# A change to a kernel

A Trainium2 kernel in Tile for eight cores. Each change is traced through the code before it is run; then its result is given, and at the end why.

## The inputs

From the reference program:

~~~python
D_MODEL = 1024
BATCH = 1
SEQ = 1024
DEPTH = 1
SB_HEADS = 8
SB_HEAD_DIM = 64
SB_WIDTH = SB_HEADS * SB_HEAD_DIM
Q_BLOCK = 128
ML_HEADS = 4
ML_HEAD_DIM = 128
ML_WIDTH = ML_HEADS * ML_HEAD_DIM
ML_CHUNK = 64
CONV_WIDTH = 4
N_BRANCH = 2
SPLIT_SIZES = (SB_WIDTH, SB_WIDTH, SB_WIDTH, SB_WIDTH,
               ML_WIDTH, ML_WIDTH, ML_WIDTH, ML_WIDTH, ML_WIDTH,
               ML_HEADS, ML_HEADS, D_MODEL, D_MODEL)
IN_COLS = 4 * SB_WIDTH + 5 * ML_WIDTH + 2 * ML_HEADS + N_BRANCH * D_MODEL
F_GATE_OFFSET = 4 * SB_WIDTH + 5 * ML_WIDTH + ML_HEADS
DEEPNORM_ALPHA = (2.0 * DEPTH) ** 0.25
DEEPNORM_BETA = (8.0 * DEPTH) ** -0.25
LN_EPS = 1e-5
kernel_name = "hybrid_stickbreak_mlstm_deepnorm_adaln"
_drawn_inputs = setup_float32
def setup_float32(seed: int = 0) -> dict:
    key = jax.random.key(0)
    ks = jax.random.split(key, 14)
    D = D_MODEL
    nrm = lambda k, shape: jax.random.normal(k, shape, jnp.float32)
    x = nrm(ks[0], (BATCH, SEQ, D))
    c = nrm(ks[1], (BATCH, D))
    w_ada = nrm(ks[2], (DEPTH, D, 3 * D)) * (0.1 * D ** -0.5)
    b_ada = 0.01 * nrm(ks[3], (DEPTH, 3 * D))
    w_in = nrm(ks[4], (DEPTH, D, IN_COLS)) * D ** -0.5
    b_in = 0.02 * nrm(ks[5], (DEPTH, IN_COLS))
    b_in = b_in.at[:, F_GATE_OFFSET:F_GATE_OFFSET + ML_HEADS].add(
        jnp.linspace(3.0, 6.0, ML_HEADS, dtype=jnp.float32))
    conv_w = nrm(ks[6], (DEPTH, CONV_WIDTH, 2 * ML_WIDTH)) * CONV_WIDTH ** -0.5
    conv_b = 0.02 * nrm(ks[7], (DEPTH, 2 * ML_WIDTH))
    ml_norm_g = 1.0 + 0.02 * nrm(ks[8], (DEPTH, ML_WIDTH))
    w_sb_proj = nrm(ks[9], (DEPTH, SB_WIDTH, D)) * (SB_WIDTH ** -0.5 * DEEPNORM_BETA)
    w_ml_proj = nrm(ks[10], (DEPTH, ML_WIDTH, D)) * (ML_WIDTH ** -0.5 * DEEPNORM_BETA)
    w_out = nrm(ks[11], (DEPTH, D, D)) * (D ** -0.5 * DEEPNORM_BETA)
    ln_g = 1.0 + 0.02 * nrm(ks[12], (DEPTH, D))
    ln_b = 0.02 * nrm(ks[13], (DEPTH, D))
    return {"x": x, "c": c, "w_ada": w_ada, "b_ada": b_ada, "w_in": w_in, "b_in": b_in,
            "conv_w": conv_w, "conv_b": conv_b, "ml_norm_g": ml_norm_g,
            "w_sb_proj": w_sb_proj, "w_ml_proj": w_ml_proj, "w_out": w_out,
            "ln_g": ln_g, "ln_b": ln_b}
def setup_float32(seed=0):
    import zlib
    import numpy as np
    out = dict(_drawn_inputs(seed))
    spreads = {}
    factors = {'b_ada': 8.0, 'conv_b': 8.0, 'ml_norm_g': 8.0, 'ln_g': 2.89, 'ln_b': 2.747}
    for name, (base, spread) in spreads.items():
        noise = np.random.default_rng([zlib.crc32(name.encode()), seed]).standard_normal(out[name].shape)
        drawn = base * np.exp(spread * noise) if base else spread * noise
        out[name] = __import__('jax').numpy.asarray(drawn.astype(out[name].dtype))
    for name, factor in factors.items():
        out[name] = (out[name] * factor).astype(out[name].dtype)
    return out
def setup_inputs():
    return {k: jnp.asarray(v).astype(jnp.bfloat16) for k, v in setup_float32(0).items()}
~~~

## The kernel

This version passes the check below.

~~~python
import concourse.bass as bass
from concourse import mybir
from concourse import libnrt
from concourse.replica_groups import get_dma_mask_from_physical, logical_to_physical_core_id
BF = mybir.dt.bfloat16
F32 = mybir.dt.float32
AF = mybir.ActivationFunctionType
OP = mybir.AluOpType
ALL8 = ("core_a", "core_b", "hbm")
G8 = [list(range(8))]
ALPHA = 2.0 ** 0.25
ALPHA_HI = 1.1875
EPS = 1e-5
QK_SCALE = 128.0 ** -0.5 / 4.0
def input_shard_spec():
    return {
        "w_ada": (None, None, ALL8),
        "b_ada": (None, ALL8),
    }
def kernel(tc, ins, outs):
    nc = tc.nc
    x, c, w_ada, b_ada, w_in, b_in = (ins[k] for k in ("x", "c", "w_ada", "b_ada", "w_in", "b_in"))
    conv_w, conv_b, ml_g = ins["conv_w"], ins["conv_b"], ins["ml_norm_g"]
    w_sb, w_ml, w_out, ln_g, ln_b = (ins[k] for k in ("w_sb_proj", "w_ml_proj", "w_out", "ln_g", "ln_b"))
    out = outs[0]
    NOSYNC = mybir.DependencyInfo(mybir.DependencyClass.NoSync, mybir.DependencyReason.DATA)
    SYNC = mybir.DependencyInfo(mybir.DependencyClass.Sync, mybir.DependencyReason.DATA)
    with (
        tc.sbuf_pool(name="sb", bufs=1) as sb,
        tc.sbuf_pool(name="rot", bufs=2) as rot,
        tc.sbuf_pool(name="rot4", bufs=4) as rot4,
        tc.psum_pool(name="psc", bufs=3) as psc,
        tc.psum_pool(name="pmm", bufs=3) as pmm,
        tc.psum_pool(name="pacc", bufs=2) as pacc,
    ):
        V, S, P, T, Q = nc.vector, nc.scalar, nc.gpsimd, nc.tensor, nc.sync
        def sc_(shape=(128, 512), dt=F32):
            return psc.tile(list(shape), dt, name="sc")
        def mm(shape=(128, 512), dt=F32):
            return pmm.tile(list(shape), dt, name="mm")
        def acc(shape=(128, 512), dt=F32):
            return pacc.tile(list(shape), dt, name="acc")
        def rsqrt_newton(v, eps, shape):
            I32 = mybir.dt.int32
            y = rot.tile(shape, F32, name="nwy")
            a = rot.tile(shape, F32, name="nwa")
            V.tensor_scalar(v, v, eps, None, OP.add)
            V.tensor_scalar(y[:].bitcast(I32), v.bitcast(I32), 1, None, OP.arith_shift_right)
            V.tensor_scalar(y[:].bitcast(I32), y[:].bitcast(I32), -1.0, 1597463007.0, OP.mult, OP.add)
            for it in range(3):
                V.tensor_tensor(a[:], y[:], y[:], OP.mult)
                V.scalar_tensor_tensor(a[:], a[:], -0.5, v, OP.mult, OP.mult)
                V.scalar_tensor_tensor(v if it == 2 else y[:], a[:], 1.5, y[:], OP.add, OP.mult)
        ccol = sb.tile([128, 8], BF, name="ccol")
        Q.dma_start(out=ccol[:], in_=c[0].rearrange("(p k) -> p k", k=8))
        ada = sb.tile([128, 8, 384], BF, name="ada", tag="ada")
        Q.dma_start(out=ada[:], in_=w_ada[0].rearrange("(p k) n -> p k n", k=8))
        bada = sb.tile([128, 3], BF, name="bada")
        Q.dma_start(out=bada[:], in_=b_ada[0].rearrange("(i p) -> p i", p=128))
        xs = sb.tile([128, 8, 1024], BF, name="xs")
        xv = x[0].rearrange("(t p) d -> p t d", p=128)
        xld = []
        def xload(lo, hi):
            xld.append(Q.dma_start(out=xs[:, :, 128 * lo:128 * hi], in_=xv[:, :, 128 * lo:128 * hi]))
        xload(0, 2)
        pidq = Q.partition_id()
        pidv = V.partition_id()
        pidt = T.partition_id()
        hq = pidq // 2
        wv_in = w_in[0].rearrange("(k p) n -> p k n", p=128)
        wqk = sb.tile([128, 8, 128], BF, name="wqk", tag="wqk")
        wzv = sb.tile([128, 8, 128], BF, name="wzv")
        wtm = sb.tile([128, 8, 130], BF, name="wtm")
        wmk = sb.tile([128, 8, 128], BF, name="wmk", tag="wmk")
        wmq = sb.tile([128, 8, 128], BF, name="wmq", tag="wmq")
        wmo = sb.tile([128, 8, 128], BF, name="wmo", tag="wmo")
        wmz = sb.tile([128, 8, 128], BF, name="wmz", tag="wmz")
        wgs = sb.tile([128, 8, 128], BF, name="wgs")
        wgm = sb.tile([128, 8, 128], BF, name="wgm")
        def wload(dst, off, n):
            Q.dma_start(out=dst, in_=wv_in[:, :, bass.ds(off, n)])
        wload(wqk[:, :, 0:64], pidq * 64, 64)
        wload(wqk[:, :, 64:128], pidq * 64 + 512, 64)
        xload(2, 4)
        xload(4, 6)
        xload(6, 8)
        NA, NBB = 9, 13
        NB = NA + NBB
        browa = sb.tile([NA, 128], BF, name="browa")
        V.memset(browa[:], 0.0)
        browb = sb.tile([NBB, 128], BF, name="browb")
        bi = b_in[0]
        sbb = bi[0:2048].rearrange("(r n) -> r n", r=4)[:, bass.ds(pidq * 64, 64)]
        Q.dma_start(out=browa[0:1, 0:128].rearrange("o (r n) -> o r n", r=2), in_=sbb[0:2, :].unsqueeze(0))
        Q.dma_start(out=browa[2:7, :], in_=bi[2048:4608].rearrange("(r n) -> r n", r=5)[:, bass.ds(hq * 128, 128)])
        Q.dma_start(out=browa[7:9, 0:1], in_=bi[4608:4616].rearrange("(r h) -> r h", r=2)[:, bass.ds(hq, 1)])
        Q.dma_start(out=browa[1:2, 0:64], in_=sbb[3:4, :])
        Q.dma_start(out=browa[1:2, 64:128], in_=sbb[2:3, :])
        wload(wtm[:, :, 0:128], hq * 128 + 3072, 128)
        wload(wtm[:, :, 128:129], hq + 4608, 1)
        wload(wtm[:, :, 129:130], hq + 4612, 1)
        wload(wmk[:], hq * 128 + 2560, 128)
        wload(wzv[:, :, 0:64], pidq * 64 + 1536, 64)
        wload(wzv[:, :, 64:128], pidq * 64 + 1024, 64)
        Q.dma_start(out=browb[0:2, :], in_=bi[4616:6664].rearrange("(r n) -> r n", r=2)[:, bass.ds(pidq * 128, 128)])
        Q.dma_start(out=browb[2:4, :], in_=conv_b[0].rearrange("(r n) -> r n", r=2)[:, bass.ds(hq * 128, 128)])
        for r in range(2):
            Q.dma_start(out=browb[4 + 4 * r:8 + 4 * r, :], in_=conv_w[0][:, bass.ds(hq * 128 + 512 * r, 128)])
        Q.dma_start(out=browb[12:13, :], in_=ml_g[0][bass.ds(hq * 128, 128)].unsqueeze(0))
        wload(wmq[:], hq * 128 + 2048, 128)
        wload(wmo[:], hq * 128 + 3584, 128)
        wload(wmz[:], hq * 128 + 4096, 128)
        wload(wgm[:], pidq * 128 + 5640, 128)
        wload(wgs[:], pidq * 128 + 4616, 128)
        wsb = sb.tile([128, 4, 1024], BF, name="wsb")
        wml = sb.tile([128, 4, 1024], BF, name="wml")
        wo = sb.tile([128, 8, 1024], BF, name="wo")
        Q.dma_start(out=wo[:], in_=w_out[0].rearrange("(k p) n -> p k n", p=128))
        Q.dma_start(out=wml[:], in_=w_ml[0].rearrange("(k p) n -> p k n", p=128))
        for r in range(8):
            Q.dma_start(
                out=wsb[16 * r:16 * r + 16, :, :],
                in_=w_sb[0][64 * r:64 * r + 64, :].rearrange("(g q) n -> q g n", q=16),
            )
        lngb = sb.tile([128, 1024], BF, name="lngb")
        lnbb = sb.tile([128, 1024], BF, name="lnbb")
        xo = sb.tile([128, 1024], BF, name="xo")
        Q.dma_start(out=xo[:], in_=x[0][bass.ds(pidq * 128, 128), :])
        Q.dma_start(out=lngb[:], in_=ln_g[0].partition_broadcast(128))
        Q.dma_start(out=lnbb[:], in_=ln_b[0].partition_broadcast(128))
        ident = sb.tile([128, 128], BF, name="ident")
        V.memset(ident[:], 0.0)
        P.affine_select(out=ident[:], in_=ident[:], compare_op=OP.not_equal, fill=1.0, base=0, pattern=[[-1, 128]], channel_multiplier=1)
        zt = sb.tile([128, 512], BF, name="zt")
        V.memset(zt[:], 0.0)
        def warm(n):
            w = acc()
            for _ in range(n):
                T.matmul(w[:], lhsT=zt[:, 0:128], rhs=zt[:], start=True, stop=True, skip_group_check=True)
        warm(10)
        cth = sb.tile([128, 8], F32, name="cth")
        S.activation(cth[:], ccol[:], AF.Tanh, scale=0.5)
        sc = sb.tile([128, 8], BF, name="silu_c")
        V.scalar_tensor_tensor(sc[:], cth[:], 1.0, ccol[:], OP.add, OP.mult)
        mps = acc()
        for i in range(3):
            for k in range(8):
                T.matmul(mps[:, i:i + 1], lhsT=ada[:, k, 128 * i:128 * i + 128], rhs=sc[:, k:k + 1], start=(k == 0), stop=(k == 7))
        warm(3)
        mown = sb.tile([128, 3], F32, name="mown")
        mo = V.scalar_tensor_tensor(mown[:], mps[:, 0:3], 0.5, bada[:], OP.mult, OP.add)
        for ld in xld[1:2]:
            tc.add_manual_dep(ld.ins, mo.ins.name, SYNC, reason="load order")
        mall = sb.tile([128, 8, 3], F32, name="mall")
        with tc.collective(replica_groups=G8, shared_outs=[mall[:]], sems=1, stream="m") as cc:
            cc.remote_dma_broadcast_einops(mall[:], mown[:], remote_sem=cc.sems[0], repeat="R p i -> S p R i")
            cc.wait_inc(cc.sems[0], 16, acquire=[mall[:]])
        modc = mall[:].rearrange("p r i -> p (r i)")
        onep = sb.tile([128, 16], F32, name="onep")
        V.tensor_scalar(onep[:], modc[:, 8:24], 1.0, None, OP.add)
        HW = 1152
        hT = sb.tile([128, 8, HW], BF, name="hT")
        V.memset(hT[:, :, 0:3], 0.0)
        V.memset(hT[:, :, 1027:HW], 0.0)
        kTa = sb.tile([104, 1024], BF, name="kTa")
        qTa = sb.tile([104, 1024], BF, name="qTa")
        def qk(k):
            for hf in range(2):
                r = T.matmul(qkp[hf][:], lhsT=wqk[:, k, :], rhs=hT[:, k, 3 + 512 * hf:515 + 512 * hf], start=(k == 0), stop=(k == 7), skip_group_check=True)
            return r
        def ev_v(k, lo, hi, tp):
            return V.tensor_scalar(hT[:, k, 3 + lo:3 + hi], tp[:, lo:hi], onep[:, k:k + 1], modc[:, k:k + 1], OP.mult, OP.add)
        def ev_s(k, lo, hi, tp):
            return S.activation(hT[:, k, 3 + lo:3 + hi], tp[:, lo:hi], AF.Identity, bias=modc[:, k:k + 1], scale=onep[:, k:k + 1])
        for k in range(8):
            if k == 6:
                qkp = [sc_(), mm()]
                for kk in range(6):
                    qk(kk)
            tp = (mm if k % 2 else sc_)((128, 1024), BF)
            for t in range(8):
                last_tp = T.transpose(tp[:, 128 * t:128 * t + 128], xs[:, t, 128 * k:128 * k + 128], ident[:])
            if k in (1, 3):
                warm(3)
            if k == 7:
                last_ev = ev_v(k, 512, 1024, tp)
                last_es = ev_s(k, 0, 512, tp)
                dsp = sb.tile([128, 1], F32, name="dsp")
                i_ = S.activation(dsp[:], onep[:, 0:1], AF.Softplus)
                tc.add_manual_dep(i_.ins, last_es.ins.name, NOSYNC, reason="table order")
            elif k % 2:
                ev_v(k, 0, 1024, tp)
            else:
                ev_s(k, 0, 1024, tp)
        qk(6)
        last_qk = qk(7)
        identf = sb.tile([128, 128], F32, name="identf")
        V.memset(identf[:], 0.0)
        P.affine_select(out=identf[:], in_=identf[:], compare_op=OP.not_equal, fill=1.0, base=0, pattern=[[-1, 128]], channel_multiplier=1)
        negmask = sb.tile([128, 128], BF, name="negmask")
        V.memset(negmask[:], 0.0)
        P.affine_select(out=negmask[:], in_=negmask[:], compare_op=OP.is_gt, fill=-30000.0, base=0, pattern=[[1, 128]], channel_multiplier=-1)
        negtri = sb.tile([128, 128], BF, name="negtri")
        V.memset(negtri[:], -1.0)
        P.affine_select(out=negtri[:], in_=negtri[:], compare_op=OP.is_ge, fill=0.0, base=0, pattern=[[-1, 128]], channel_multiplier=1)
        triinc = sb.tile([128, 128], F32, name="triinc")
        V.memset(triinc[:], 1.0)
        P.affine_select(out=triinc[:], in_=triinc[:], compare_op=OP.is_ge, fill=0.0, base=0, pattern=[[1, 128]], channel_multiplier=-1)
        mlmask = sb.tile([128, 128], F32, name="mlmask")
        V.memset(mlmask[:], 0.0)
        P.affine_select(out=mlmask[:], in_=mlmask[:], compare_op=OP.is_ge, fill=-1e30, base=0, pattern=[[1, 128]], channel_multiplier=-1)
        onesf = sb.tile([128, 128], F32, name="onesf")
        V.memset(onesf[:], 1.0)
        onesb = sb.tile([128, 128], BF, name="onesb")
        V.memset(onesb[:], 1.0)
        selT = sb.tile([128, 64], BF, name="selT")
        V.memset(selT[:], 0.0)
        V.memset(selT[:, 0:64:9], 1.0)
        sele = sb.tile([8, 2, 4], F32, name="sele")
        V.memset(sele[:], 0.0)
        P.affine_select(out=sele[:], in_=sele[:], compare_op=OP.not_equal, fill=1.0, base=0, pattern=[[-1, 2], [-2, 4]], channel_multiplier=1)
        sel8 = sb.tile([8, 1024], BF, name="sel8")
        V.memset(sel8[:], -1.0)
        P.affine_select(out=sel8[:], in_=sel8[:], compare_op=OP.is_gt, fill=0.0, base=0, pattern=[[-1, 8], [0, 128]], channel_multiplier=1)
        aid = sb.tile([128, 2, 128], BF, name="aid")
        V.tensor_scalar(aid[:, 0, :], ident[:], ALPHA_HI, None, OP.mult)
        V.tensor_scalar(aid[:, 1, :], ident[:], ALPHA - ALPHA_HI, None, OP.mult)
        epsc = sb.tile([128, 1], F32, name="epsc")
        V.memset(epsc[:], EPS)
        par = sb.tile([128, 2], F32, name="par")
        V.memset(par[:, 0:1], 0.0)
        V.memset(par[:, 1:2], 1.0)
        flag = sb.tile([128, 1], F32, name="flag")
        V.tensor_copy(flag[:], par[:, bass.ds(pidv % 2, 1)])
        bc = sb.tile([128, NB], F32, name="bc")
        bch = sb.tile([128, NB], F32, name="bch")
        bps = acc((128, NA), BF)
        tpa = T.transpose(bps[:], browa[:], ident[0:NA, 0:NA])
        bcp = V.tensor_copy(bc[:, 0:NA], bps[:])
        tc.add_manual_dep(bcp.ins, last_ev.ins.name, NOSYNC, reason="after h")
        tc.add_manual_dep(tpa.ins, last_tp.ins.name, NOSYNC, reason="after h")
        V.tensor_scalar(bch[:, 0:NA], bc[:, 0:NA], 0.5, None, OP.mult)
        b8 = sb.tile([128, 1], F32, name="b8")
        V.tensor_scalar(b8[:], bc[:, 0:1], 0.125, None, OP.mult)
        for hf in range(2):
            cols = slice(512 * hf, 512 * hf + 512)
            last_qe = V.tensor_scalar(kTa[0:64, cols], qkp[hf][64:128, :], bc[64:128, 0:1], None, OP.add)
            i_ = S.activation(qTa[0:64, cols], qkp[hf][0:64, :], AF.Identity, bias=b8[0:64, :], scale=0.125)
        P.memset(kTa[64:104, :], 0.0)
        P.memset(qTa[64:104, :], 0.0)
        P.tensor_copy(kTa[64:72, :], sel8[:])
        P.tensor_copy(kTa[96:104, :], sel8[:])
        diag = sb.tile([128, 8, 128], BF, name="diag")
        vps = acc()
        for r, w0, w in ((4, 0, 128), (7, 128, 1), (8, 129, 1)):
            i_ = T.matmul(vps[:, w0:w0 + w], lhsT=ident[0:NA, r:r + 1].to_broadcast([NA, 128]), rhs=browa[:, 0:w], start=True, stop=True)
            tc.add_manual_dep(i_.ins, last_qk.ins.name, NOSYNC, reason="after q, k")
        vrow = sb.tile([128, 130], F32, name="vrow")
        V.tensor_copy(vrow[:], vps[:, 0:130])
        bps2 = acc((128, NBB), BF)
        i_ = T.transpose(bps2[:], browb[:], ident[0:NBB, 0:NBB])
        tc.add_manual_dep(i_.ins, last_qk.ins.name, NOSYNC, reason="after q, k")
        i_ = V.tensor_copy(bc[:, NA:NB], bps2[:])
        tc.add_manual_dep(i_.ins, last_qe.ins.name, NOSYNC, reason="after q, k")
        V.tensor_scalar(bch[:, NA:NB], bc[:, NA:NB], 0.5, None, OP.mult)
        g1b = sb.tile([128, 1024], BF, name="g1b", tag="ada")
        dgs = sb.tile([128, 8, 128], BF, name="dgs")
        for i in range(8):
            P.tensor_scalar(dgs[:, i, :], ident[:], onep[:, 8 + i:9 + i], None, OP.mult)
        for hf in range(2):
            gps = acc()
            for i in range(4):
                dg = dgs[:, 4 * hf + i, :]
                i_ = T.matmul(gps[:, 128 * i:128 * i + 128], lhsT=onesb[:], rhs=dg, start=True, stop=True)
                tc.add_manual_dep(i_.ins, last_qk.ins.name, NOSYNC, reason="after q, k")
            i_ = V.tensor_copy(g1b[:, 512 * hf:512 * hf + 512], gps[:])
            tc.add_manual_dep(i_.ins, last_qe.ins.name, NOSYNC, reason="after q, k")
        wog = wo
        for k in range(8):
            P.tensor_tensor(wog[:, k, :], wo[:, k, :], g1b[:], OP.mult)
        sp = sb.tile([128, 8, 1024], BF, name="sp")
        last_sp = None
        def ranges(j):
            r = []
            if j < 4:
                r.append((128 * j, 512))
            r.append((max(512, 128 * j), 1024))
            return r
        def score(ps, j, lo, hi, rows, extra=None):
            w = hi - lo
            isd = lo <= 128 * j < hi
            last = extra is None and not isd
            T.matmul(ps[:, 0:w], lhsT=kTa[0:rows, 128 * j:128 * j + 128], rhs=qTa[0:rows, lo:hi], start=True, stop=last, skip_group_check=True)
            if isd:
                T.matmul(ps[:, 128 * j - lo:128 * j - lo + 128], lhsT=ident[:], rhs=negmask[:], start=False, stop=extra is None, skip_group_check=True)
            if extra is not None:
                T.matmul(ps[:, 0:w], lhsT=negtri[:], rhs=extra[:, lo:hi], start=False, stop=True, skip_group_check=True)
        for j in range(8):
            for lo, hi in ranges(j):
                ps = sc_()
                score(ps, j, lo, hi, 64)
                last_sp = S.activation(sp[:, j, lo:hi], ps[:, 0:hi - lo], AF.Softplus)
        vt = sb.tile([128, 8, 129], BF, name="vt")
        iff = sb.tile([128, 8, 2], F32, name="iff")
        V.memset(vt[:, :, 128:129], 1.0)
        for b in range(4):
            ps = mm((128, 2, 130))
            for u in range(2):
                t = 2 * b + u
                for k in range(8):
                    T.matmul(ps[:, u, :], lhsT=hT[:, k, 3 + 128 * t:131 + 128 * t], rhs=wtm[:, k, :], start=(k == 0), stop=(k == 7))
            V.tensor_tensor(iff[:, 2 * b:2 * b + 2, :], ps[:, :, 128:130], vrow[:, 128:130].unsqueeze(1).to_broadcast([128, 2, 2]), OP.add)
            V.tensor_tensor(vt[:, 2 * b:2 * b + 2, 0:128], ps[:, :, 0:128], vrow[:, 0:128].unsqueeze(1).to_broadcast([128, 2, 128]), OP.add)
        nlf = sb.tile([128, 8], F32, name="nlf")
        last_sp = S.activation(nlf[:], iff[:, :, 1], AF.Softplus, scale=-1.0)
        def act(*a, **k):
            i = S.activation(*a, **k)
            tc.add_manual_dep(i.ins, last_sp.ins.name, NOSYNC, reason="table order")
            return i
        sz = sb.tile([64, 1024], BF, name="sz")
        vT = sb.tile([128, 1024], BF, name="vT")
        vs = sb.tile([128, 8, 64], BF, name="vs")
        for hf in range(2):
            cols = slice(512 * hf, 512 * hf + 512)
            ps = mm()
            for k in range(8):
                T.matmul(ps[:], lhsT=wzv[:, k, :], rhs=hT[:, k, 3 + 512 * hf:515 + 512 * hf], start=(k == 0), stop=(k == 7))
            V.tensor_scalar(vT[64:128, cols], ps[64:128, :], bc[64:128, 1:2], None, OP.add)
            th = rot.tile([128, 512], BF, name="th")
            act(th[0:64, :], ps[0:64, :], AF.Tanh, scale=0.5, bias=bch[0:64, 1:2])
            yb = rot.tile([128, 512], BF, name="yb")
            act(yb[0:64, :], ps[0:64, :], AF.Identity, bias=bc[0:64, 1:2])
            V.scalar_tensor_tensor(sz[:, cols], th[0:64, :], 1.0, yb[0:64, :], OP.add, OP.mult)
        tp = mm((128, 8, 64), BF)
        for j in range(8):
            T.transpose(tp[:, j, :], vT[64:128, 128 * j:128 * j + 128], ident[64:128, 64:128])
        V.tensor_copy(vs[:], tp[:])
        gp = acc()
        T.matmul(gp[:, 0:8], lhsT=triinc[:], rhs=nlf[:], start=True, stop=True)
        T.matmul(gp[:, 8:16], lhsT=onesf[:], rhs=nlf[:], start=True, stop=True)
        tot = sb.tile([128, 9], F32, name="tot")
        V.memset(tot[:, 0:1], 0.0)
        V.tensor_copy(tot[:, 1:9], gp[:, 8:16])
        pre = sb.tile([128, 9], F32, name="pre")
        V.tensor_tensor_scan(pre[:], tot[:], tot[:], 0.0, OP.add, OP.bypass)
        nB = sb.tile([128, 8], F32, name="nB")
        V.tensor_tensor(nB[:], gp[:, 0:8], pre[:, 0:8], OP.add)
        av = sb.tile([128, 8], F32, name="av")
        V.tensor_tensor(av[:], nB[:], iff[:, :, 0], OP.add)
        gt = acc()
        T.transpose(gt[0:8, 0:128], av[:], identf[:])
        T.transpose(gt[0:8, 128:256], nB[:], identf[:])
        a8 = sb.tile([8, 256], F32, name="a8")
        V.tensor_copy(a8[:], gt[0:8, 0:256])
        cm8 = sb.tile([8, 128], F32, name="cm8")
        V.tensor_tensor_scan(cm8[:], a8[:, 0:128], a8[:, 0:128], -3e38, OP.max, OP.bypass)
        dcm = sb.tile([8, 8], F32, name="dcm")
        V.tensor_scalar(dcm[:], identf[0:8, 0:8], cm8[:, 127:128], None, OP.mult)
        gr = acc()
        T.matmul(gr[:, 0:8], lhsT=onesf[0:8, :], rhs=dcm[:], start=True, stop=True)
        Rr = sb.tile([128, 9], F32, name="Rr")
        V.memset(Rr[:, 0:1], 0.0)
        V.tensor_tensor_scan(Rr[:, 1:9], gr[:, 0:8], onesf[:, 0:8], 0.0, OP.max, OP.bypass)
        T.matmul(gr[0:8, 16:17], lhsT=Rr[0:1, 0:8], rhs=onesf[0:1, 0:1], start=True, stop=True)
        Rc = sb.tile([8, 1], F32, name="Rc")
        V.tensor_copy(Rc[:], gr[0:8, 16:17])
        off = (pidv % 2) * 64
        M8 = sb.tile([8, 64], F32, name="M8")
        V.tensor_scalar(M8[:], cm8[:, bass.ds(off, 64)], Rc[:], None, OP.max)
        x8 = sb.tile([8, 64], F32, name="x8")
        V.tensor_tensor(x8[:], a8[:, bass.ds(off + 128, 64)], M8[:], OP.subtract)
        M8d = sb.tile([8, 8, 64], F32, name="M8d")
        V.tensor_tensor(M8d[:], M8[:].unsqueeze(1).to_broadcast([8, 8, 64]), identf[0:8, 0:8].unsqueeze(2).to_broadcast([8, 8, 64]), OP.mult)
        Mbc = acc((128, 8, 64))
        T.matmul(Mbc[:].rearrange("p j t -> p (j t)"), lhsT=onesf[0:8, :], rhs=M8d[:].rearrange("p j t -> p (j t)"), start=True, stop=True)
        mml = sb.tile([128, 64], F32, name="mml")
        V.tensor_copy(mml[:], mlmask[:, bass.ds(off, 64)])
        am = sb.tile([128, 8, 64], F32, name="am")
        V.tensor_tensor(am[:], av[:].unsqueeze(2).to_broadcast([128, 8, 64]), mml[:].unsqueeze(1).to_broadcast([128, 8, 64]), OP.add)
        Ein = sb.tile([128, 8, 64], F32, name="Ein")
        V.tensor_tensor(Ein[:], am[:], Mbc[:], OP.subtract)
        Win = sb.tile([128, 8, 64], F32, name="Win")
        V.tensor_tensor(Win[:], Rr[:, 0:8].unsqueeze(2).to_broadcast([128, 8, 64]), Mbc[:], OP.subtract)
        wkin = sb.tile([128, 8], F32, name="wkin")
        V.tensor_tensor(wkin[:], av[:], Rr[:, 1:9], OP.subtract)
        dcin = sb.tile([128, 8], F32, name="dcin")
        V.tensor_tensor(dcin[:], Rr[:, 0:8], Rr[:, 1:9], OP.subtract)
        wk = sb.tile([128, 8], F32, name="wk")
        act(wk[:], wkin[:], AF.Exp)
        dec = sb.tile([128, 8], F32, name="dec")
        act(dec[:], dcin[:], AF.Exp)
        ex8 = sb.tile([8, 64], F32, name="ex8")
        act(ex8[:], x8[:], AF.Exp)
        Ew = sb.tile([128, 8, 64], BF, name="Ew")
        act(Ew[:], Ein[:], AF.Exp)
        Wq = sb.tile([128, 8, 64], BF, name="Wq")
        act(Wq[:], Win[:], AF.Exp)
        gx = acc()
        for e in range(2):
            T.matmul(gx[64 * e:64 * e + 64, 0:4], lhsT=ex8[:], rhs=sele[:, e, :], start=True, stop=True)
        expm = sb.tile([128, 4], F32, name="expm")
        V.tensor_copy(expm[:], gx[:, 0:4])
        for i in range(8):
            V.tensor_scalar(diag[:, i, :], ident[:], bc[:, 13 + i:14 + i], None, OP.mult)
        kpre = sb.tile([128, 1028], BF, name="kpre")
        V.memset(kpre[:, 0:3], 0.0)
        for hf in range(2):
            ps = mm()
            for k in range(8):
                T.matmul(ps[:], lhsT=wmk[:, k, :], rhs=hT[:, k, 3 + 512 * hf:515 + 512 * hf], start=(k == 0), stop=(k == 7))
            V.tensor_scalar(kpre[:, 3 + 512 * hf:515 + 512 * hf], ps[:], bc[:, 3:4], None, OP.add)
        kT = sb.tile([128, 1024], BF, name="kT")
        for hf in range(2):
            ps = mm()
            for tap in range(4):
                T.matmul(ps[:], lhsT=diag[:, 4 + tap, :], rhs=kpre[:, tap + 512 * hf:tap + 512 * hf + 512], start=(tap == 0), stop=(tap == 3))
            th = rot.tile([128, 512], BF, name="th")
            act(th[:], ps[:], AF.Tanh, scale=0.5, bias=bch[:, 12:13])
            yb = rot.tile([128, 512], BF, name="yb")
            act(yb[:], ps[:], AF.Identity, bias=bc[:, 12:13])
            V.scalar_tensor_tensor(kT[:, 512 * hf:512 * hf + 512], th[:], 1.0, yb[:], OP.add, OP.mult)
        offt = (pidt % 2) * 64
        def halves(k, lo, w, j0, j1):
            return hT[:, k, bass.ds(offt + lo, 1024)].rearrange("p (j w) -> p j w", w=128)[:, j0:j1, 0:w]
        qpre = sb.tile([128, 8, 67], BF, name="qpre")
        for e in range(2):
            ps = mm((128, 4, 67))
            for k in range(8):
                T.matmul(ps[:], lhsT=wmq[:, k, :], rhs=halves(k, 0, 67, 4 * e, 4 * e + 4), start=(k == 0), stop=(k == 7))
            V.tensor_scalar(qpre[:, 4 * e:4 * e + 4, :], ps[:], bc[:, 2:3], None, OP.add)
        V.tensor_scalar(qpre[:, 0, 0:3], qpre[:, 0, 0:3], flag[:], None, OP.mult)
        ps = mm((128, 8, 64))
        for tap in range(4):
            T.matmul(ps[:], lhsT=diag[:, tap, :], rhs=qpre[:, :, tap:tap + 64], start=(tap == 0), stop=(tap == 3))
        thq = rot.tile([128, 8, 64], BF, name="th")
        act(thq[:], ps[:], AF.Tanh, scale=0.5, bias=bch[:, 11:12])
        ybq = rot.tile([128, 8, 64], BF, name="yb")
        act(ybq[:], ps[:], AF.Identity, bias=bc[:, 11:12])
        qT = sb.tile([128, 8, 64], BF, name="qT")
        V.scalar_tensor_tensor(qT[:], thq[:], 1.0, ybq[:], OP.add, OP.mult)
        qs = sb.tile([128, 8, 64], BF, name="qs")
        V.scalar_tensor_tensor(qs[:], qT[:], QK_SCALE, Wq[:], OP.mult, OP.mult)
        po = mm((128, 8, 64))
        for k in range(8):
            T.matmul(po[:], lhsT=wmo[:, k, :], rhs=halves(k, 3, 64, 0, 8), start=(k == 0), stop=(k == 7))
        to = sb.tile([128, 8, 64], BF, name="to")
        act(to[:], po[:], AF.Tanh, scale=0.5, bias=bch[:, 5:6])
        pz = mm((128, 8, 64))
        for k in range(8):
            T.matmul(pz[:], lhsT=wmz[:, k, :], rhs=halves(k, 3, 64, 0, 8), start=(k == 0), stop=(k == 7))
        tz = sb.tile([128, 8, 64], BF, name="tz")
        act(tz[:], pz[:], AF.Tanh, scale=0.5, bias=bch[:, 6:7])
        zb = sb.tile([128, 8, 64], BF, name="zb")
        act(zb[:], pz[:], AF.Identity, bias=bc[:, 6:7])
        g1 = sb.tile([128, 8, 64], BF, name="g1")
        V.scalar_tensor_tensor(g1[:], to[:], 1.0, zb[:], OP.add, OP.mult)
        g2 = sb.tile([128, 8, 64], BF, name="g2")
        V.scalar_tensor_tensor(g2[:], tz[:], 1.0, g1[:], OP.add, OP.mult)
        gq = sb.tile([128, 1], F32, name="gq")
        V.tensor_scalar(gq[:], bc[:, 21:22], 0.25, None, OP.mult)
        kw = sb.tile([128, 8, 128], BF, name="kw")
        tp = mm((128, 8, 128), BF)
        for j in range(7):
            T.transpose(tp[:, j, :], kT[:, 128 * j:128 * j + 128], ident[:])
        V.tensor_tensor(kw[:, 0:7, :], tp[:, 0:7, :], wk[:, 0:7].unsqueeze(2).to_broadcast([128, 7, 128]), OP.mult)
        Cf = sb.tile([128, 8, 129], F32, name="Cf")
        Cb = sb.tile([128, 8, 129], BF, name="Cb")
        dps = []
        for j in range(7):
            if j % 3 == 0:
                dps.append(mm((128, 3, 129)))
            T.matmul(dps[-1][:, j % 3, :], lhsT=kw[:, j, :], rhs=vt[:, j, :], start=True, stop=True)
        for j in range(7):
            d = dps[j // 3][:, j % 3, :]
            if j == 0:
                V.tensor_copy(Cf[:, 1, :], d)
            else:
                V.scalar_tensor_tensor(Cf[:, j + 1, :], Cf[:, j, :], dec[:, j:j + 1], d, OP.mult, OP.add)
            S.copy(Cb[:, j + 1, :], Cf[:, j + 1, :])
        ps = mm((128, 8, 64))
        for j in range(8):
            T.matmul(ps[:, j, :], lhsT=kT[:, 128 * j:128 * j + 128], rhs=qT[:, j, :], start=True, stop=True)
        sT = sb.tile([128, 8, 64], BF, name="sT")
        V.scalar_tensor_tensor(sT[:], ps[:], QK_SCALE, Ew[:], OP.mult, OP.mult)
        hn = sb.tile([128, 4, 128], BF, name="hn")
        rden = sb.tile([128, 4], F32, name="rden")
        rd2 = sb.tile([128, 4], F32, name="rd2")
        mv = sb.tile([128, 4, 2], F32, name="mv")
        coef = sb.tile([128, 4], F32, name="coef")
        npss = []
        for gg in range(2):
            nps = mm((128, 2, 129))
            npss.append(nps)
            for u in range(2):
                g = 2 * gg + u
                for e in range(2):
                    j = 2 * g + e
                    o = nps[64 * e:64 * e + 64, u, :]
                    T.matmul(o, lhsT=sT[:, j, :], rhs=vt[:, j, :], start=True, stop=(j == 0))
                    if j:
                        T.matmul(o, lhsT=qs[:, j, :], rhs=Cb[:, j, :], start=False, stop=True)
            sl = slice(2 * gg, 2 * gg + 2)
            V.scalar_tensor_tensor(rden[:, sl], nps[:, :, 128], -1.0, expm[:, sl], OP.mult, OP.max)
            V.tensor_tensor(rden[:, sl], rden[:, sl], nps[:, :, 128], OP.max)
            for u in range(2):
                g = 2 * gg + u
                st = rot.tile([128, 6], F32, name="st")
                V.bn_stats(st[:], nps[:, u, 0:128])
                V.bn_aggr(mv[:, g, :], st[:])
        V.reciprocal(rden[:], rden[:])
        V.tensor_tensor(rd2[:], rden[:], rden[:], OP.mult)
        V.tensor_tensor(coef[:], mv[:, :, 1], rd2[:], OP.mult)
        rsqrt_newton(coef[:], EPS, [128, 4])
        V.tensor_tensor(coef[:], coef[:], rden[:], OP.mult)
        nmu = sb.tile([128, 4], F32, name="nmu")
        V.scalar_tensor_tensor(nmu[:], mv[:, :, 0], -1.0, coef[:], OP.mult, OP.mult)
        for g in range(4):
            src = npss[g // 2][:, g % 2, 0:128]
            if g % 2:
                act(hn[:, g, :], src, AF.Identity, bias=nmu[:, g:g + 1], scale=coef[:, g:g + 1])
            else:
                V.tensor_scalar(hn[:, g, :], src, mv[:, g, 0:1], coef[:, g:g + 1], OP.subtract, OP.mult)
        tph = mm((128, 4, 128), BF)
        for g in range(4):
            T.transpose(tph[:, g, :], hn[:, g, :], ident[:])
        mls = sb.tile([128, 8, 64], BF, name="mls")
        V.scalar_tensor_tensor(mls[:].rearrange("p j t -> p (j t)"), tph[:].rearrange("p g t -> p (g t)"), gq[:], g2[:].rearrange("p j t -> p (j t)"), OP.mult, OP.mult)
        mlr = sb.tile([128, 8, 64], BF, name="mlr")
        with tc.collective(replica_groups=G8, shared_outs=[mlr[:]], sems=1, stream="ml") as cc:
            cc.remote_dma_broadcast_einops(mlr[:], mls[:], remote_sem=cc.sems[0], rearrange="R p S t -> S p R t")
            cc.wait_inc(cc.sems[0], 16, acquire=[mlr[:]])
        tps = sc_()
        for jj in range(4):
            for hf in (1, 0):
                for o in range(2):
                    j = 2 * jj + o
                    if hf == 0 and j > 3:
                        continue
                    lo = max(512 * hf, 128 * j)
                    pb = 64 * hf + 32 * o
                    T.matmul(tps[pb:pb + 8, lo - 512 * hf:512], lhsT=selT[:, 8 * j:8 * j + 8], rhs=sp[:, j, lo:512 * hf + 512], start=(jj == 0), stop=(jj == (3 if hf else 1)), skip_group_check=True)
        V.tensor_copy(qTa[64:72, 0:512], tps[0:8, :])
        act(qTa[96:104, 128:512], tps[32:40, 128:512], AF.Identity)
        V.tensor_copy(qTa[64:72, 512:1024], tps[64:72, :])
        act(qTa[96:104, 512:1024], tps[96:104, :], AF.Identity)
        avp = [acc(), acc()]
        for j in range(8):
            for lo, hi in ranges(j):
                ps = sc_()
                score(ps, j, lo, hi, 104, extra=sp[:, j, :])
                at = rot4.tile([128, 512], BF, name="at")
                act(at[:, 0:hi - lo], ps[:, 0:hi - lo], AF.Exp)
                hf = lo // 512
                T.matmul(avp[hf][0:64, lo - 512 * hf:hi - 512 * hf], lhsT=vs[:, j, :], rhs=at[:, 0:hi - lo], start=(j == 0), stop=(j == (3 if hf == 0 else 7)), skip_group_check=True)
        sbs = sb.tile([64, 8, 128], BF, name="sbs")
        sbsf = sbs[:].rearrange("p s t -> p (s t)")
        for hf in range(2):
            cols = slice(512 * hf, 512 * hf + 512)
            V.scalar_tensor_tensor(sbsf[:, cols], avp[hf][0:64, :], 0.5, sz[:, cols], OP.mult, OP.mult)
        ysr = sb.tile([128, 4, 128], BF, name="ysr")
        with tc.collective(replica_groups=G8, shared_outs=[ysr[:]], sems=1, stream="sb") as cc:
            cc.remote_dma_broadcast_einops(ysr[:], sbs[:], remote_sem=cc.sems[0], rearrange="R (g q) S t -> S (R q) g t", sizes={"q": 16})
            cc.wait_inc(cc.sems[0], 16, acquire=[ysr[:]])
        gsr = sb.tile([128, 8, 128], BF, name="gsr")
        gmr = sb.tile([128, 8, 128], BF, name="gmr")
        for w, bcol, dst, nm in ((wgm, 10, gmr, "gm"), (wgs, 9, gsr, "gs")):
            sgm = sb.tile([128, 1024], BF, name="sg" + nm)
            for hf in range(2):
                ps = sc_()
                for k in range(8):
                    T.matmul(ps[:], lhsT=w[:, k, :], rhs=hT[:, k, 3 + 512 * hf:515 + 512 * hf], start=(k == 0), stop=(k == 7))
                tg = rot.tile([128, 512], F32, name="tg")
                act(tg[:], ps[:], AF.Tanh, scale=0.5, bias=bch[:, bcol:bcol + 1])
                V.tensor_scalar(sgm[:, 512 * hf:512 * hf + 512], tg[:], 0.5, 0.5, OP.mult, OP.add)
            with tc.collective(replica_groups=G8, shared_outs=[dst[:]], sems=1, stream=nm) as cc:
                cc.remote_dma_broadcast_einops(dst[:], sgm[:].rearrange("p (s t) -> p s t", s=8), remote_sem=cc.sems[0], rearrange="R p S t -> S p R t")
                cc.wait_inc(cc.sems[0], 16, acquire=[dst[:]])
        mlk = mlr[:].rearrange("p (h e) t -> p h (e t)", e=2)
        u = sb.tile([128, 8, 128], BF, name="u", tag="wmq")
        uf = u[:].rearrange("p r t -> p (r t)")
        tm_ = sb.tile([128, 1024], BF, name="tm_", tag="wqk")
        ts_ = sb.tile([128, 1024], BF, name="ts_", tag="wmk")
        for hf in range(2):
            cols = slice(512 * hf, 512 * hf + 512)
            ysb = sc_()
            for i in range(4):
                for k in range(4):
                    T.matmul(ysb[:, 128 * i:128 * i + 128], lhsT=wsb[:, k, 128 * (4 * hf + i):128 * (4 * hf + i) + 128], rhs=ysr[:, k, :], start=(k == 0), stop=(k == 3))
            last_ts = V.tensor_tensor(ts_[:, cols], ysb[:], gsr[:].rearrange("p r t -> p (r t)")[:, cols], OP.mult)
        for hf in range(2):
            cols = slice(512 * hf, 512 * hf + 512)
            yml = mm()
            for i in range(4):
                for k in range(4):
                    T.matmul(yml[:, 128 * i:128 * i + 128], lhsT=wml[:, k, 128 * (4 * hf + i):128 * (4 * hf + i) + 128], rhs=mlk[:, k, :], start=(k == 0), stop=(k == 3))
            i_ = V.tensor_tensor(tm_[:, cols], yml[:], gmr[:].rearrange("p r t -> p (r t)")[:, cols], OP.mult)
            tc.add_manual_dep(i_.ins, last_ts.ins.name, NOSYNC, reason="order")
            V.tensor_tensor(uf[:, cols], ts_[:, cols], tm_[:, cols], OP.add)
        yps = [acc(), acc()]
        st2 = sb.tile([128, 4, 6], F32, name="st2")
        for hf in range(2):
            for a in range(2):
                T.matmul(yps[hf][:], lhsT=aid[:, a, :], rhs=xo[:, 512 * hf:512 * hf + 512], start=(a == 0), stop=False, skip_group_check=True)
        for hf in range(2):
            for k in range(4):
                T.matmul(yps[hf][:], lhsT=u[:, k, :], rhs=wog[:, k, 512 * hf:512 * hf + 512], start=False, stop=False, skip_group_check=True)
        for q in range(4):
            for k in range(4, 8):
                T.matmul(yps[q // 2][:, 256 * (q % 2):256 * (q % 2) + 256], lhsT=u[:, k, :], rhs=wog[:, k, 256 * q:256 * q + 256], start=False, stop=(k == 7), skip_group_check=True)
        for q in range(4):
            V.bn_stats(st2[:, q, :], yps[q // 2][:, 256 * (q % 2):256 * (q % 2) + 256])
        mv2 = sb.tile([128, 2], F32, name="mv2")
        V.bn_aggr(mv2[:], st2[:].rearrange("p a b -> p (a b)"))
        rs = sb.tile([128, 1], F32, name="rs")
        sq = sb.tile([128, 1], F32, name="sq")
        o1 = sb.tile([128, 1024], BF, name="o1", tag="wmz")
        fin = sb.tile([128, 1024], BF, name="fin", tag="wmo")
        h0, h1 = slice(0, 512), slice(512, 1024)
        act(sq[:], mv2[:, 1:2], AF.Sqrt, bias=epsc[:])
        V.scalar_tensor_tensor(o1[:, h0], yps[0][:], mv2[:, 0:1], lngb[:, h0], OP.subtract, OP.mult)
        V.reciprocal(rs[:], sq[:])
        nb2 = sb.tile([128, 1], F32, name="nb2")
        V.scalar_tensor_tensor(nb2[:], mv2[:, 0:1], -1.0, rs[:], OP.mult, OP.mult)
        act(o1[:, h1], yps[1][:], AF.Identity, bias=nb2[:], scale=rs[:])
        V.scalar_tensor_tensor(fin[:, h0], o1[:, h0], rs[:], lnbb[:, h0], OP.mult, OP.add)
        V.tensor_tensor(o1[:, h1], o1[:, h1], lngb[:, h1], OP.mult)
        V.tensor_tensor(fin[:, h1], o1[:, h1], lnbb[:, h1], OP.add)
        full = xs
        ov = out[0].rearrange("(r p) d -> p r d", p=128)
        with tc.collective(replica_groups=G8, shared_outs=[full[:]], sems=7, stream="fin") as cc:
            for arm in tc.SwitchCoreId([mybir.EngineType.Pool], n=128):
                rank = arm.logical % 8
                base = arm.logical - rank
                dst = logical_to_physical_core_id(base, arm.node_id_4)
                if rank == 0:
                    cc.wait_entry_barrier(synchronizes=[])
                    for src in range(1, 8):
                        phys = logical_to_physical_core_id(base + src, arm.node_id_4)
                        mask = get_dma_mask_from_physical(phys, dst)
                        cc.wait_inc(cc.sems[src - 1], 2 * bin(mask).count("1"), acquire=[full[:, src, :]])
                else:
                    pa = libnrt.PhysicalAddress.from_phys(dst)
                    mask = get_dma_mask_from_physical(arm.pa.phys, dst)
                    for cols in (h0, h1):
                        cc.remote_dma(full[:, rank, cols], fin[:, cols], remote_sem=cc.sems[rank - 1], pid=pa.pnc, routing_id=pa.rid, dma_engine_mask=mask)
        Q.dma_start(out=ov[:, 0, :], in_=fin[:])
        for r_ in range(1, 8):
            Q.dma_start(out=ov[:, r_, :], in_=full[:, r_, :])
~~~

## The check

Each version is built for the chip and then run in the instruction-level simulator with its race detector on. The run must end, and the outputs must be finite and agree with the reference within bounds. A version can fail by a data race, a semaphore race, a deadlock, NaN or inf, wrong values, a read of memory that it has not written, or a refusal by the build. The simulator fills memory that was never written with NaN and refuses most reads of bytes that still belong to an earlier tile. Tile gives a tile its slot at its first write; tiles of one tag take their slots in the order in which the code first writes them, while other ready work may be reordered; a deadlock over slots is found when the kernel is built.

## Change 1, to the kernel above

~~~diff
--- before.py
+++ after.py
@@ -172,27 +172,20 @@
             return V.tensor_scalar(hT[:, k, 3 + lo:3 + hi], tp[:, lo:hi], onep[:, k:k + 1], modc[:, k:k + 1], OP.mult, OP.add)
         def ev_s(k, lo, hi, tp):
             return S.activation(hT[:, k, 3 + lo:3 + hi], tp[:, lo:hi], AF.Identity, bias=modc[:, k:k + 1], scale=onep[:, k:k + 1])
+        qkp = [sc_(), mm()]
         for k in range(8):
-            if k == 6:
-                qkp = [sc_(), mm()]
-                for kk in range(6):
-                    qk(kk)
             tp = (mm if k % 2 else sc_)((128, 1024), BF)
             for t in range(8):
                 last_tp = T.transpose(tp[:, 128 * t:128 * t + 128], xs[:, t, 128 * k:128 * k + 128], ident[:])
-            if k in (1, 3):
-                warm(3)
-            if k == 7:
-                last_ev = ev_v(k, 512, 1024, tp)
-                last_es = ev_s(k, 0, 512, tp)
-                dsp = sb.tile([128, 1], F32, name="dsp")
-                i_ = S.activation(dsp[:], onep[:, 0:1], AF.Softplus)
-                tc.add_manual_dep(i_.ins, last_es.ins.name, NOSYNC, reason="table order")
-            elif k % 2:
-                ev_v(k, 0, 1024, tp)
-            else:
-                ev_s(k, 0, 1024, tp)
-        qk(6)
+            if k == 1:
+                warm(2)
+            last_ev = ev_v(k, 384, 1024, tp)
+            last_es = ev_s(k, 0, 384, tp)
+            if k:
+                qk(k - 1)
+        dsp = sb.tile([128, 1], F32, name="dsp")
+        i_ = S.activation(dsp[:], onep[:, 0:1], AF.Softplus)
+        tc.add_manual_dep(i_.ins, last_es.ins.name, NOSYNC, reason="table order")
         last_qk = qk(7)
         identf = sb.tile([128, 128], F32, name="identf")
         V.memset(identf[:], 0.0)
@@ -275,9 +268,6 @@
                 tc.add_manual_dep(i_.ins, last_qk.ins.name, NOSYNC, reason="after q, k")
             i_ = V.tensor_copy(g1b[:, 512 * hf:512 * hf + 512], gps[:])
             tc.add_manual_dep(i_.ins, last_qe.ins.name, NOSYNC, reason="after q, k")
-        wog = wo
-        for k in range(8):
-            P.tensor_tensor(wog[:, k, :], wo[:, k, :], g1b[:], OP.mult)
         sp = sb.tile([128, 8, 1024], BF, name="sp")
         last_sp = None
         def ranges(j):
@@ -300,23 +290,67 @@
                 ps = sc_()
                 score(ps, j, lo, hi, 64)
                 last_sp = S.activation(sp[:, j, lo:hi], ps[:, 0:hi - lo], AF.Softplus)
-        vt = sb.tile([128, 8, 129], BF, name="vt")
+        def to_partner(dst, src, stream):
+            with tc.collective(replica_groups=G8, shared_outs=[dst], sems=1, stream=stream) as cc:
+                for arm in tc.SwitchCoreId([mybir.EngineType.Pool], n=128):
+                    rank = arm.logical % 8
+                    peer = logical_to_physical_core_id(arm.logical - rank + (rank ^ 1), arm.node_id_4)
+                    pa = libnrt.PhysicalAddress.from_phys(peer)
+                    mask = get_dma_mask_from_physical(arm.pa.phys, peer)
+                    back = get_dma_mask_from_physical(peer, arm.pa.phys)
+                    cc.remote_dma(dst, src, remote_sem=cc.sems[0], pid=pa.pnc, routing_id=pa.rid, dma_engine_mask=mask)
+                    cc.wait_inc(cc.sems[0], bin(back).count("1"), acquire=[dst])
+        own = (pidt % 2) * 512
+        vxf = sb.tile([128, 2, 4, 67], F32, name="vx")
+        vx = vxf[:].bitcast(BF)
         iff = sb.tile([128, 8, 2], F32, name="iff")
-        V.memset(vt[:, :, 128:129], 1.0)
-        for b in range(4):
+        V.memset(vx[:, 0, :, 128:130], 1.0)
+        for b in range(2):
             ps = mm((128, 2, 130))
             for u in range(2):
                 t = 2 * b + u
                 for k in range(8):
-                    T.matmul(ps[:, u, :], lhsT=hT[:, k, 3 + 128 * t:131 + 128 * t], rhs=wtm[:, k, :], start=(k == 0), stop=(k == 7))
-            V.tensor_tensor(iff[:, 2 * b:2 * b + 2, :], ps[:, :, 128:130], vrow[:, 128:130].unsqueeze(1).to_broadcast([128, 2, 2]), OP.add)
-            V.tensor_tensor(vt[:, 2 * b:2 * b + 2, 0:128], ps[:, :, 0:128], vrow[:, 0:128].unsqueeze(1).to_broadcast([128, 2, 128]), OP.add)
+                    T.matmul(ps[:, u, :], lhsT=hT[:, k, bass.ds(own + 3 + 128 * t, 128)], rhs=wtm[:, k, :], start=(k == 0), stop=(k == 7))
+            V.tensor_tensor(vxf[:, 0, 2 * b:2 * b + 2, 65:67], ps[:, :, 128:130], vrow[:, 128:130].unsqueeze(1).to_broadcast([128, 2, 2]), OP.add)
+            V.tensor_tensor(vx[:, 0, 2 * b:2 * b + 2, 0:128], ps[:, :, 0:128], vrow[:, 0:128].unsqueeze(1).to_broadcast([128, 2, 128]), OP.add)
+        to_partner(vxf[:, 1], vxf[:, 0], "pv")
+        slot = [pidt % 2, (pidt + 1) % 2]
+        V.tensor_copy(iff[:, 0:4, :], vxf[:, bass.ds(pidv % 2, 1), :, 65:67].rearrange("p s j w -> p (s j) w"))
+        V.tensor_copy(iff[:, 4:8, :], vxf[:, bass.ds((pidv + 1) % 2, 1), :, 65:67].rearrange("p s j w -> p (s j) w"))
+        vt = sb.tile([128, 8, 130], BF, name="vt")
+        V.tensor_copy(vt[:, 0:4, :], vx[:, bass.ds(pidv % 2, 1), :, 0:130].rearrange("p s j w -> p (s j) w"))
+        V.tensor_copy(vt[:, 4:8, :], vx[:, bass.ds((pidv + 1) % 2, 1), :, 0:130].rearrange("p s j w -> p (s j) w"))
         nlf = sb.tile([128, 8], F32, name="nlf")
         last_sp = S.activation(nlf[:], iff[:, :, 1], AF.Softplus, scale=-1.0)
         def act(*a, **k):
             i = S.activation(*a, **k)
             tc.add_manual_dep(i.ins, last_sp.ins.name, NOSYNC, reason="table order")
             return i
+        for i in range(8):
+            V.tensor_scalar(diag[:, i, :], ident[:], bc[:, 13 + i:14 + i], None, OP.mult)
+        kpre = sb.tile([128, 2, 260], BF, name="kpre")
+        for e in range(2):
+            ps = mm()
+            for k in range(8):
+                T.matmul(ps[:, 0:259], lhsT=wmk[:, k, :], rhs=hT[:, k, bass.ds(own + 256 * e, 259)], start=(k == 0), stop=(k == 7))
+            V.tensor_scalar(kpre[:, e, 0:259], ps[:, 0:259], bc[:, 3:4], None, OP.add)
+        V.tensor_scalar(kpre[:, 0, 0:3], kpre[:, 0, 0:3], flag[:], None, OP.mult)
+        kx = sb.tile([128, 2, 512], BF, name="kx")
+        ps = mm((128, 2, 256))
+        for tap in range(4):
+            T.matmul(ps[:], lhsT=diag[:, 4 + tap, :], rhs=kpre[:, :, tap:tap + 256], start=(tap == 0), stop=(tap == 3))
+        th = rot.tile([128, 512], BF, name="th")
+        act(th[:], ps[:].rearrange("p e t -> p (e t)"), AF.Tanh, scale=0.5, bias=bch[:, 12:13])
+        yb = rot.tile([128, 512], BF, name="yb")
+        act(yb[:], ps[:].rearrange("p e t -> p (e t)"), AF.Identity, bias=bc[:, 12:13])
+        V.scalar_tensor_tensor(kx[:, 0, :], th[:], 1.0, yb[:], OP.add, OP.mult)
+        to_partner(kx[:, 1], kx[:, 0], "pk")
+        kxl = kx[:].rearrange("p s t -> p (s t)")
+        def kT(j):
+            return kxl[:, bass.ds(slot[j // 4] * 512 + 128 * (j % 4), 128)]
+        wog = wo
+        for k in range(8):
+            P.tensor_tensor(wog[:, k, :], wo[:, k, :], g1b[:], OP.mult)
         sz = sb.tile([64, 1024], BF, name="sz")
         vT = sb.tile([128, 1024], BF, name="vT")
         vs = sb.tile([128, 8, 64], BF, name="vs")
@@ -400,25 +434,6 @@
             T.matmul(gx[64 * e:64 * e + 64, 0:4], lhsT=ex8[:], rhs=sele[:, e, :], start=True, stop=True)
         expm = sb.tile([128, 4], F32, name="expm")
         V.tensor_copy(expm[:], gx[:, 0:4])
-        for i in range(8):
-            V.tensor_scalar(diag[:, i, :], ident[:], bc[:, 13 + i:14 + i], None, OP.mult)
-        kpre = sb.tile([128, 1028], BF, name="kpre")
-        V.memset(kpre[:, 0:3], 0.0)
-        for hf in range(2):
-            ps = mm()
-            for k in range(8):
-                T.matmul(ps[:], lhsT=wmk[:, k, :], rhs=hT[:, k, 3 + 512 * hf:515 + 512 * hf], start=(k == 0), stop=(k == 7))
-            V.tensor_scalar(kpre[:, 3 + 512 * hf:515 + 512 * hf], ps[:], bc[:, 3:4], None, OP.add)
-        kT = sb.tile([128, 1024], BF, name="kT")
-        for hf in range(2):
-            ps = mm()
-            for tap in range(4):
-                T.matmul(ps[:], lhsT=diag[:, 4 + tap, :], rhs=kpre[:, tap + 512 * hf:tap + 512 * hf + 512], start=(tap == 0), stop=(tap == 3))
-            th = rot.tile([128, 512], BF, name="th")
-            act(th[:], ps[:], AF.Tanh, scale=0.5, bias=bch[:, 12:13])
-            yb = rot.tile([128, 512], BF, name="yb")
-            act(yb[:], ps[:], AF.Identity, bias=bc[:, 12:13])
-            V.scalar_tensor_tensor(kT[:, 512 * hf:512 * hf + 512], th[:], 1.0, yb[:], OP.add, OP.mult)
         offt = (pidt % 2) * 64
         def halves(k, lo, w, j0, j1):
             return hT[:, k, bass.ds(offt + lo, 1024)].rearrange("p (j w) -> p j w", w=128)[:, j0:j1, 0:w]
@@ -461,7 +476,7 @@
         kw = sb.tile([128, 8, 128], BF, name="kw")
         tp = mm((128, 8, 128), BF)
         for j in range(7):
-            T.transpose(tp[:, j, :], kT[:, 128 * j:128 * j + 128], ident[:])
+            T.transpose(tp[:, j, :], kT(j), ident[:])
         V.tensor_tensor(kw[:, 0:7, :], tp[:, 0:7, :], wk[:, 0:7].unsqueeze(2).to_broadcast([128, 7, 128]), OP.mult)
         Cf = sb.tile([128, 8, 129], F32, name="Cf")
         Cb = sb.tile([128, 8, 129], BF, name="Cb")
@@ -469,7 +484,7 @@
         for j in range(7):
             if j % 3 == 0:
                 dps.append(mm((128, 3, 129)))
-            T.matmul(dps[-1][:, j % 3, :], lhsT=kw[:, j, :], rhs=vt[:, j, :], start=True, stop=True)
+            T.matmul(dps[-1][:, j % 3, :], lhsT=kw[:, j, :], rhs=vt[:, j, 0:129], start=True, stop=True)
         for j in range(7):
             d = dps[j // 3][:, j % 3, :]
             if j == 0:
@@ -479,7 +494,7 @@
             S.copy(Cb[:, j + 1, :], Cf[:, j + 1, :])
         ps = mm((128, 8, 64))
         for j in range(8):
-            T.matmul(ps[:, j, :], lhsT=kT[:, 128 * j:128 * j + 128], rhs=qT[:, j, :], start=True, stop=True)
+            T.matmul(ps[:, j, :], lhsT=kT(j), rhs=qT[:, j, :], start=True, stop=True)
         sT = sb.tile([128, 8, 64], BF, name="sT")
         V.scalar_tensor_tensor(sT[:], ps[:], QK_SCALE, Ew[:], OP.mult, OP.mult)
         hn = sb.tile([128, 4, 128], BF, name="hn")
@@ -496,7 +511,7 @@
                 for e in range(2):
                     j = 2 * g + e
                     o = nps[64 * e:64 * e + 64, u, :]
-                    T.matmul(o, lhsT=sT[:, j, :], rhs=vt[:, j, :], start=True, stop=(j == 0))
+                    T.matmul(o, lhsT=sT[:, j, :], rhs=vt[:, j, 0:129], start=True, stop=(j == 0))
                     if j:
                         T.matmul(o, lhsT=qs[:, j, :], rhs=Cb[:, j, :], start=False, stop=True)
             sl = slice(2 * gg, 2 * gg + 2)
@@ -644,5 +659,5 @@
                     for cols in (h0, h1):
                         cc.remote_dma(full[:, rank, cols], fin[:, cols], remote_sem=cc.sems[rank - 1], pid=pa.pnc, routing_id=pa.rid, dma_engine_mask=mask)
         Q.dma_start(out=ov[:, 0, :], in_=fin[:])
-        for r_ in range(1, 8):
+        for r_ in (1, 4, 5, 2, 6, 3, 7):
             Q.dma_start(out=ov[:, r_, :], in_=full[:, r_, :])
~~~

### Trace

1. Hunks in order.
 - h loop: `qkp = [sc_(), mm()]` moves ahead of the loop. `qk(k - 1)` runs inside each trip but the first, every `tp` is drained by both `ev_v` (384:1024) and `ev_s` (0:384), and there are fewer `warm` calls. Tags `sc`, `mm`, `acc`.
 - The `wog` products on Pool move later.
 - `to_partner` is new: one semaphore each, streams "pv" and "pk". New `vx` [128,2,4,67] F32 with a BF view; `vt` becomes [128,8,130]; `iff` is filled from `vx`.
 - `diag`, `kpre` [128,2,260] and `kx` [128,2,512] move up; `kT` becomes a function.
 - The old k block goes; readers use `kT(j)` and `vt[:, j, 0:129]`.
 - The final loop order becomes (1,4,5,2,6,3,7).

2. Slots in the h loop. Do the long-lived `qkp` tiles starve the rotation? First writes for `sc`: tp0, then qkp[0] (by `qk(0)` at k=1), tp2, tp4, tp6. For `mm`: tp1, qkp[1], tp3, tp5, tp7. Each tag has three slots, so one is held by `qkp` and two rotate. tp2 takes the third `sc` slot, and tp4 needs only tp0 evacuated. Evacuation of tp0 needs `onep` and `modc`, not `qkp`. No cycle forms. `qkp` is released by `kTa[0:64, cols]` and `qTa[0:64, cols]` afterwards.

3. Accumulation. `start=(k == 0), stop=(k == 7)`: trip k=1 issues `qk(0)`, k=4 issues `qk(3)`, k=7 issues `qk(6)`, then `last_qk = qk(7)`. All eight terms occur once, in order. The transposes between them write other tiles, hence other banks, so the PSUM page's zero region, which is one bank, does not reach `qkp`.

4. Does the split drain leave a hole or a collision? Columns 3..386 come from `ev_s` and 387..1026 from `ev_v`; together they are the 1024 tokens. Both engines read one bank, and the Trainium skill's PSUM page makes even read against read a collision. Both reads name the same tile `tp`, and Tile orders same-bank accesses of two engines within a tensor. Closed. `last_ev`, `last_es` and `last_tp` are left at k=7, so later manual dependencies point to existing earlier instructions. `dsp` follows `last_es` by its NoSync edge.

5. Bytes of `vx`. A row of 67 fp32 words is 134 bf16. v takes bf16 0:128, the ones 128:130 (word 64), and gates take words 65:67 (bf16 130:134). They are disjoint and complete. `for b in range(2)` with `2 * b:2 * b + 2` covers j=0..3, so `vxf[:, 0]` is fully written before it is sent. Word starts are 4-byte aligned and bf16 rows have even stride.

6. Which tokens? The even core has `own`=0: columns 3+128t for t=0..3, last end 3+384+128=515. The odd core has `own`=512: last end 1027, inside 1152. Columns are `own + 3 + token`, matching the old `3 + 128 * t`. `hq = pidq // 2`, so ranks 2h and 2h+1 share head weights and `rank ^ 1` is the other half of the same head. The even core's slot 0 holds tokens 0..511; the odd core's slot 0 holds 512..1023 and slot 1 the partner's 0..511. `vxf[:, bass.ds(pidv % 2, 1)...]` for `iff[:, 0:4]` gives slot 0 on even and 1 on odd; the other half uses `(pidv + 1) % 2`, giving 1 and 0. Right on both. Merging `(s j)` has s of size 1, so it is one stride. `vt` column 128 receives 1.0; column 129 is also 1.0 and unread.

7. Does the exchange hang? Each arm issues `cc.remote_dma(dst, src, ...)` first and then `cc.wait_inc(...)`. Neither partner waits for the other's data before sending its own. The sources `vxf[:, 0]` and `kx[:, 0]` depend on PE, Vector and ScalarE work, none of which waits on a later Pool instruction. Pool work needed before (`dgs`, the `kTa` and `qTa` memsets, masks) stands ahead of it in the code. The delayed `wog` products are needed only by the output projection. For "pk", the `th` activation waits on `nlf`, which waits on "pv", already past. Both cores run "pv" then "pk" in the same order.

8. Semaphore value. The sender uses `get_dma_mask_from_physical(arm.pa.phys, peer)`; the receiver expects `back`, the mask from peer to itself, so the arguments agree. The final collective waits `2 * bin(mask).count("1")` for two column DMAs, so one DMA contributes one count per mask bit. Here one DMA arrives, and the wait is `bin(back).count("1")`. Each collective has its own `cc.sems[0]` with a single writer, the partner. No other increment can meet the wait.

9. Entry order: can the partner write before the receiver is ready? In "fin", only the receive-only rank 0 calls `cc.wait_entry_barrier`, while ranks that send call only `remote_dma`. In `to_partner` every rank sends, as the "fin" senders do. The handling inside `remote_dma` is not printed. The destinations `vxf[:, 1]` and `kx[:, 1]` have no earlier local writer or reader, and their tags are used once in a `bufs=1` pool, so no previous tile owns those bytes. `acquire=[dst]` orders the later reads. `kxl` and the dynamic slices span both slots, so they depend on that acquire.

10. k convolution. For e=0 on the even core, columns 0:259 are tokens -3..255; the first three are zero plus bias, then multiplied by `flag`=0, giving the old zero padding. On the odd core, columns 512:771 are tokens 509..767 and `flag`=1 keeps them. e=1 ends at 768+259=1027. Tap 3 reads `kpre[:, :, 3:259]`; column 259 is never read, so its unwritten bytes do not matter. Output [128,2,256] fp32 is 2048 bytes, one bank. `diag[:, 4 + tap, :]` is written just above from `bc` columns 17..20, as before.

11. `kT(j)`. j=0 on odd: slot 1, offset 512, the partner's tokens 0..127. j=3 on even: 384..511. j=4 on odd: slot 0, offset 0, token 512. j=6 on even: 512+256=768. The maximum end is 1024. These offsets use `pidt`, the TensorE value, and the Vector slices use `pidv`. A register-held offset on the stationary operand is new; earlier TensorE dynamic reads were moving operands (`halves`). The Trainium skill does not state a rule against it; the operand is [128,128] bf16 in SBUF with unit step. This remains a small build risk.

12. Slots later: `mm` tiles go through two v tiles, two `kpre` tiles, the convolution tile, then the z/v tiles. Each is freed by Vector or ScalarE readers that need no later `mm` slot. The convolution tile waits on "pv" through the table-order edge, which needs no further `mm` tile. `rot` `th` and `yb` are read once each before reuse.

13. Space: vx +2144, vt +16, kpre 2056 to 1040, kx equal to old kT: about 1.1 KiB more per partition. A rough listing of tiles totals near 200,000 of about 212,992 bytes; no overflow. The final order (1,4,5,2,6,3,7) covers every row once.

14. No step leads to a failure. The riskiest new access is the partner's write into `vxf[:, 1]` and `kx[:, 1]`, closed by `cc.wait_inc(cc.sems[0], bin(back).count("1"), acquire=[dst])`. The leftovers are builder handling of dynamic stationary operands and dynamic slices of a bitcast view. The forecast is a pass.

Verdict before the run: it passes the check (chance of passing: 77 in 100).

### Result

The version passed the check.

## Why change 1 passed

A near version produced NaN or inf:

~~~text
concourse.bass_interp.WorkerFailure: Worker process crashed during simulation: 1 (exit code 1), 2 (exit code 1), 3 (exit code 1), 4 (exit code 1), 5 (exit code 1), 6 (exit code 1), 7 (exit code 1), 8 (exit code 1)
Worker 1 raised bass_rust.NonfiniteError: vx_500 has 10 nan elements, 0.014575559701492536%
(The other workers' errors are in this exception's `raised`, and on stderr.)
~~~

From that version to this one:

~~~diff
--- before.py
+++ after.py
@@ -302,7 +302,6 @@
                     cc.wait_inc(cc.sems[0], bin(back).count("1"), acquire=[dst])
         own = (pidt % 2) * 512
-        VW = 134
-        vx = sb.tile([128, 2, 4, VW], BF, name="vx")
-        vxf = vx[:].bitcast(F32)
+        vxf = sb.tile([128, 2, 4, 67], F32, name="vx")
+        vx = vxf[:].bitcast(BF)
         iff = sb.tile([128, 8, 2], F32, name="iff")
         V.memset(vx[:, 0, :, 128:130], 1.0)
@@ -315,5 +314,5 @@
             V.tensor_tensor(vxf[:, 0, 2 * b:2 * b + 2, 65:67], ps[:, :, 128:130], vrow[:, 128:130].unsqueeze(1).to_broadcast([128, 2, 2]), OP.add)
             V.tensor_tensor(vx[:, 0, 2 * b:2 * b + 2, 0:128], ps[:, :, 0:128], vrow[:, 0:128].unsqueeze(1).to_broadcast([128, 2, 128]), OP.add)
-        to_partner(vx[:, 1], vx[:, 0], "pv")
+        to_partner(vxf[:, 1], vxf[:, 0], "pv")
         slot = [pidt % 2, (pidt + 1) % 2]
         V.tensor_copy(iff[:, 0:4, :], vxf[:, bass.ds(pidv % 2, 1), :, 65:67].rearrange("p s j w -> p (s j) w"))
~~~

The riskiest place is the packed `vx` exchange: each row carries bf16 v in elements 0:128, ones in 128:130, and fp32 gates in words 65:67.

In the near version the tile was bf16, and `to_partner(vx[:, 1], vx[:, 0], "pv")` moved it as bf16. A gate's low 16 bits are arbitrary mantissa bits and can spell a bf16 NaN. The message fits: 10 nan elements at 0.014575559701492536% means 68608 elements, which is 128·4·134, one slot of `vx` counted in bf16. The message names no instruction, but the 128·4·2 = 1024 gate words are the only source left: the lines that write elements 0:130 are the same in both versions, and the passing run reads those elements as bf16 with finite outputs.

The passing version declares `vxf` as F32 and sends `vxf[:, 1], vxf[:, 0]`. A gate is then one finite word. A pair of bf16 values is one fp32 word whose exponent comes from the upper element, so finite v cannot make it NaN or inf. Later bf16 reads stop at `0:130`, before the gates, and `iff` reads words 65:67 as fp32.

The deciding rule is read from the message's count and from the lines that differ: elements are judged in the dtype under which they are moved. Both transfers have equal source and destination dtypes and move the same bytes, so the near version's NaN would probably not exist as a value on a chip (not run).

The trace in hindsight. The forecast was right. Step 5 came nearest: it recounts correctly (67 words, gates at bf16 130:134, ones at word 64), but stops at "disjoint and complete" and never asks how gate bits read as bf16, the risk that the near version met. Step 6's token and slot map and step 8's one count per mask bit hold. Step 9 rested on the unprinted inside of `remote_dma`, and step 13 on a rough listing. The pass settles, for build and simulator, the doubts of steps 11 and 14 over a register-held stationary operand and dynamic slices of a bitcast view.

To carry over. When a change packs fp32 values into a bf16 tile for a transfer, check that every element is finite in the dtype under which it is moved. Here fp32 words holding finite bf16 pairs stay finite, while halves of fp32 gates read as bf16 need not.
